# Two-layer transformer forward pass with sparse-attention, retention and recurrent mixers

A Trainium2 kernel in Tile, and a series of changes to it. Each change is traced through the code, then its result is given.

The kernel carries 256 tokens, held as two 128-row tiles `x0` and `x1`, through the norm, FFN and mixer phases that `emit` walks. Most weights are listed in `self.plan`, fetched ahead of use and split into high and low parts, and `mm3` multiplies them in three passes into one-bank PSUM tiles of the tags `ps`, `pq` and `px`. Work beside the projections is written as generators; `tick` and `need` step them in an order that `Meter` chooses by modelled engine times. Intermediate tiles share 38 slots of tag `u`, larger ones five slots of tag `kr`. Semaphores and slot waits are generated from the accesses to each tile.

## The inputs

The reference program's inputs, by name, type and shape:

~~~text
x: float32 [1, 256, 1024]
norm_ffn1: float32 [2, 1024]
w_ffn1_gate: float32 [2, 1024, 2816]
w_ffn1_up: float32 [2, 1024, 2816]
w_ffn1_down: float32 [2, 2816, 1024]
norm_mix: float32 [2, 1024]
w_in: float32 [2, 1024, 2840]
pos_ck: float32 [2, 32, 64]
w_ck1: float32 [2, 2048, 256]
w_ck2: float32 [2, 256, 64]
pos_cv: float32 [2, 32, 64]
w_cv1: float32 [2, 2048, 256]
w_cv2: float32 [2, 256, 64]
w_out: float32 [2, 1024, 1024]
norm_ffn2: float32 [2, 1024]
w_ffn2_gate: float32 [2, 1024, 2816]
w_ffn2_up: float32 [2, 1024, 2816]
w_ffn2_down: float32 [2, 2816, 1024]
norm_final: float32 [1024]
norm1_g_2: float32 [2, 1024]
w_in_2: float32 [2, 1024, 7424]
rw_mu_2: float32 [2, 1792]
rw_w0_2: float32 [2, 512]
rw_w_up_2: float32 [2, 64, 512]
rw_a0_2: float32 [2, 512]
rw_a_up_2: float32 [2, 64, 512]
rw_g_up_2: float32 [2, 128, 512]
rw_k_k_2: float32 [2, 512]
rw_k_a_2: float32 [2, 512]
rw_r_k_2: float32 [2, 8, 64]
rw_lnx_g_2: float32 [2, 8, 64]
rw_lnx_b_2: float32 [2, 8, 64]
sg_ln_g_2: float32 [2, 512]
sg_ln_b_2: float32 [2, 512]
sg_w_s_2: float32 [2, 4, 128, 128]
sg_b_2: float32 [2, 4, 128]
w_branch_2: float32 [2, 3, 512, 1024]
w_out_2: float32 [2, 1024, 1024]
norm2_g_2: float32 [2, 1024]
ffn_w_up_2: float32 [2, 1024, 5632]
ffn_conv_w_2: float32 [2, 3, 5632]
ffn_conv_b_2: float32 [2, 5632]
ffn_w_down_2: float32 [2, 2816, 1024]
final_g_2: float32 [1024]
~~~

## The kernel

This version passes the check below. Parts that the changes do not touch are left out, as marked.

~~~python
import math
from contextlib import ExitStack
import numpy as np
import concourse.bass as bass
import concourse.tile as tile
from concourse import mybir
F32 = mybir.dt.float32
F32R = mybir.dt.float32r
BF16 = mybir.dt.bfloat16
U32 = mybir.dt.uint32
AF = mybir.ActivationFunctionType
ALU = mybir.AluOpType
AX = mybir.AxisListType
P = 128
D = 1024
S = 256
NT = 2
DFF = 2816
DEPTH = 2
KD = D // P
EPS = 1e-6
GN_EPS = 64e-5
NEG = -1e30
BIG = 3.0e38
EM05 = math.exp(-0.5)
NORMS = ["norm_ffn1", "norm_mix", "norm_ffn2", "norm1_g_2", "norm2_g_2"]
# ... lines 27 to 66 left out
CST, COFF = constants()
UNIT = np.zeros((P, 16, 32), np.float32)
# ... lines 69 to 71 left out
def lay_out(inputs):
# ... lines 73 to 86 left out
    out["rows"] = np.concatenate(
        [a[n].reshape(DEPTH, -1) for n in ("rw_mu_2", "rw_w0_2", "rw_a0_2", "rw_k_k_2", "rw_k_a_2", "rw_r_k_2",
                                           "rw_lnx_g_2", "rw_lnx_b_2", "sg_ln_g_2", "sg_ln_b_2")], 1)
    for n in ("w_ffn1_gate", "w_ffn1_up", "w_ffn1_down", "w_in", "w_ck1", "w_ck2", "w_cv1", "w_cv2", "w_out",
              "w_ffn2_gate", "w_ffn2_up", "w_ffn2_down", "norm_final", "w_in_2", "rw_w_up_2", "rw_a_up_2",
              "rw_g_up_2", "w_branch_2", "w_out_2", "ffn_w_up_2", "ffn_w_down_2", "final_g_2"):
        out[n] = a[n]
    return {k: np.ascontiguousarray(v) for k, v in out.items()}
class Meter:
    def __init__(self):
        self.t = dict.fromkeys(("PE", "DVE", "ACT", "POOL", "SP"), 0.0)
        self.data, self.used, self.slot, self.cut, self.rings, self.last, self.func = {}, {}, {}, {}, {}, 0.0, None
    def new(self, tile, tag, bufs):
        ring = self.rings.setdefault(tag, [])
        if len(ring) >= bufs:
            self.slot[tile.tensor.name] = self.used.get(ring[-bufs], 0.0)
        ring.append(tile.tensor.name)
    def key(self, ap):
        name = ap.tensor.name
        div = self.cut.get(name)
        return name if div is None else (name, ap.offset // div % 2)
    def of(self, aps):
        return max((self.data.get(self.key(a), 0.0) for a in aps), default=0.0)
    def add(self, eng, op, args, kw):
        aps = [a for a in list(args) + list(kw.values()) if hasattr(a, "tensor") and hasattr(a, "free_size")]
        out = [a for a in (args[0] if args else kw.get("out"), kw.get("accum_out")) if a is not None]
        ins = [a for a in aps if all(a is not o for o in out)]
        start = max([self.t[eng]] + [self.data.get(self.key(a), 0.0) + 0.1 for a in ins]
                    + [self.slot.get(a.tensor.name, 0.0) for a in out])
        n = out[0].free_size()
        if op == "dma_start":
            self.t[eng] = start + (1.0 if eng == "POOL" else 0.05)
            end = start + n * out[0].partition_size() * 4e-6 / 0.35 + 2.0
        else:
            if eng == "PE":
                m = args[1].free_size()
                if op == "transpose":
                    cost = n / 1200
                elif args[2].dtype == F32:
                    cost = max(n, m) / 600 * (1.0 if m > 64 else 0.6 if m > 32 else 0.3)
                else:
                    cost = max(n, 2 * m) / 2400
                cost += 0.003
            elif eng == "DVE":
                cost = 0.07 + max(a.free_size() for a in aps) / 960
            elif eng == "ACT":
                cost = (0.02 if op == "copy" else 0.06) + n * 0.00092
                func = args[2] if len(args) > 2 else None
                if func not in (None, AF.Copy, AF.Identity, AF.Square, self.func):
                    if (self.func, func) not in ((AF.Tanh, AF.Sigmoid), (AF.Sigmoid, AF.Tanh)):
# ... lines 137 to 153 left out
    def __init__(self, engine, name, meter):
        self.engine, self.name, self.meter = engine, name, meter
    def __getattr__(self, op):
        f = getattr(self.engine, op)
        def call(*args, **kw):
            self.meter.add(self.name, op, args, kw)
            return f(*args, **kw)
        return call
class Engines:
    def __init__(self, nc, meter):
        for k, n in (("tensor", "PE"), ("vector", "DVE"), ("scalar", "ACT"), ("gpsimd", "POOL"), ("sync", "SP")):
            setattr(self, k, Metered(getattr(nc, k), n, meter))
class Task:
    def __init__(self, gen, rank):
        self.gen, self.rank = gen, rank
        self.ready = 0.0
        self.cond = None
ROWS = {"mu": 0, "w0": 1792, "a0": 2304, "k_k": 2816, "k_a": 3328, "r_k": 3840, "lnx_g": 4352, "lnx_b": 4864,
        "ln_g": 5376, "ln_b": 5888}
RET, SG, GATE = 1792, 3328, 4352
NUNIT = 38
NRAW, NSPLIT, AHEAD, PACE = 5, 6, 3, 1.0
class Builder:
    def __init__(self, tc, ctx, A, out):
        self.tc, self.A, self.out = tc, A, out
        self.meter = Meter()
        nc = self.nc = Engines(tc.nc, self.meter)
        self.cp = ctx.enter_context(tc.tile_pool(name="cp", bufs=1))
        self.wp = ctx.enter_context(tc.tile_pool(name="wp", bufs=NRAW))
        self.up = ctx.enter_context(tc.tile_pool(name="up", bufs=5))
        self.sp = ctx.enter_context(tc.tile_pool(name="sp", bufs=1))
        self.pp = ctx.enter_context(tc.tile_pool(name="pp", bufs=8, space=bass.MemoryType.PSUM))
        self.dp = ctx.enter_context(tc.tile_pool(name="dp", bufs=2, space=bass.MemoryType.DRAM))
        self.tasks = []
        self.plan, self.dma_next, self.split_next, self.take_next, self.freed, self.lagged = [], 0, 0, 0, 0, 0
        self.raws, self.parts = {}, {}
        self.halves = [2, 2]
    def constants(self):
        nc, A = self.nc, self.A
        self.x = [self.cp.tile([P, D], F32, name=f"x{t}") for t in range(NT)]
        for x in self.x:
            self.meter.cut[x.tensor.name] = 512
        self.ident = self.cp.tile([P, P], F32, name="ident")
        self.gains = self.cp.tile([P, len(NORMS) * DEPTH * KD], F32, name="gains")
        self.cst = self.cp.tile([P, CST.shape[1] - P], F32, name="cst")
        self.mh = self.cp.tile([P, 8], F32, name="mh")
        self.dbd = self.cp.tile([P, 16, P], F32, name="dbd")
# ... lines 201 to 210 left out
        def rest():
            yield lambda: self.take_next >= 4
            nc.scalar.dma_start(self.cst, A["cst"][:, P:])
        self.begin(rest(), 0)
    def begin(self, gen, rank=0):
        self.tasks.append(Task(gen, rank))
        self.tasks.sort(key=lambda x: x.rank)
# ... lines 218 to 238 left out
    def tick(self, limit=3.0):
        m = self.meter
        end = m.t["PE"] + limit
        between = any(x.rank < 0 for x in self.tasks)
        if not between:
            self.fetch(self.lagged)
        while m.t["PE"] < end:
            late = m.t["DVE"] > m.t["PE"] + 5.0
            task = next((x for x in self.runnable() if x.ready <= m.t["PE"] and not (late and x.rank > 2)), None)
            if task is None:
                break
            self.step(task)
        if between:
            self.fetch(self.lagged, PACE)
        self.lagged = self.freed
    def need(self, cond):
        while not cond():
            r = self.runnable()
            now = self.meter.t["PE"]
            self.step(next((x for x in r if x.ready <= now), None) or min(r, key=lambda x: x.ready))
    def join(self):
        self.need(lambda: not self.tasks)
    def c(self, name):
        o, n = COFF[name]
        return self.cst[:, o - P:o - P + n]
    def u(self, name, dt=F32, n=512):
        t = self.up.tile([P, n], dt, tag="u", bufs=NUNIT, name=name)
        return t
    def ps(self, name, tag="px"):
        bufs = 4 if tag == "px" else 2
        t = self.pp.tile([P, 512], F32, tag=tag, bufs=bufs, name=name)
        self.meter.new(t, tag, bufs)
        return t
    def small(self, name, n, bufs=4):
        return self.sp.tile([P, n], F32, tag=f"{name}", bufs=bufs, name=name)
    def bcast(self, ap, n):
        return bass.AP(tensor=ap.tensor, offset=ap.offset, ap=[[0, P], [1, n]])
    def row(self, l, name, n=512, o=0):
        t = self.u(f"row_{name}")
        self.nc.sync.dma_start(t[:, :n], self.bcast(self.A["rows"][l, ROWS[name] + o:ROWS[name] + o + n], n))
        return t
    def fetch(self, freed, pace=BIG):
        nc = self.nc
        while True:
            did = False
            if self.dma_next < len(self.plan) and self.dma_next < self.split_next + NRAW:
                ap, k, n = self.plan[self.dma_next]
                raw = self.wp.tile([P, 1024], F32, tag="raw", bufs=NRAW, name="raw")
# ... lines 287 to 293 left out
            if (i < self.dma_next and i < self.take_next + AHEAD and i < freed + NSPLIT
# ... lines 295 to 298 left out
                h = self.wp.tile([P, 1024], F32R, tag="wh", bufs=NSPLIT, name="wh")
                lo = self.wp.tile([P, 1024], F32R, tag="wl", bufs=NSPLIT, name="wl")
# ... lines 301 to 310 left out
    def take(self, k, n):
        i = self.take_next
        assert self.plan[i][1:] == (k, n)
        while i not in self.parts:
            self.fetch(max(self.lagged, i + 1 - NSPLIT))
        self.take_next += 1
        return self.parts.pop(i)
    def free(self):
        self.freed += 1
    def proj_plan(self, w, r0, kn, c0, n):
        per = max(1, 1024 // n)
        for k0 in range(0, kn, per):
            kk = min(per, kn - k0)
            self.plan.append((self.rows_of(w, r0 + k0 * P, kk, c0, n), kk, n))
    def accum_plan(self, w, r0, kn):
        for k in range(kn):
            self.plan.append((self.rows_of(w, r0 + k * P, 1, 0, D), 1, D))
    def rows_of(self, w, r0, k, c0, n):
        return w[r0:r0 + k * P, c0:c0 + n].rearrange("(k p) f -> p k f", p=P)
    def mm3(self, out, ah, al, bh, bl, first, last):
        mm = self.nc.tensor.matmul
        mm(out, ah, bh, start=first, stop=False)
        mm(out, ah, bl, start=False, stop=False)
        mm(out, al, bh, start=False, stop=last)
    def proj(self, xT, kn, n, evac, tag="ps", head=False):
        ps = [self.ps(f"pj{t}", tag) for t in range(NT)]
        per = max(1, 1024 // n)
        first = min(NSPLIT - 1, kn // per) if head else 1
        if head:
            self.need(lambda: self.ready_xT[0])
        k0 = 0
        while k0 < kn:
            W = []
            for t in range(NT):
                k = k0
                for i in range(first):
                    kk = min(per, kn - k)
                    if t == 0:
                        W.append(self.take(kk, n))
                    wh, wl = W[i]
                    for j in range(kk):
                        ah, al = xT(k, t)
                        self.mm3(ps[t][:, :n], ah, al, wh[:, j], wl[:, j], k == 0, k == kn - 1)
                        k += 1
                        if t == NT - 1 and j == kk - 1:
                            self.free()
                        if k == kn:
                            evac(t, ps[t])
                        self.tick()
            k0, first = k, 1
    def accum(self, hT, kn, after, scale=1.0, tail=NSPLIT - 1):
        acc = [None, None]
        W = {}
        def mm(k, t, bs=(0, 1)):
            ah, al = hT(k, t)
            if acc[t] is None:
                acc[t] = [self.ps(f"acc{t}{b}", ("ps", "pq")[t]) for b in range(2)]
            wh, wl = W[k]
            for b in bs:
                c = slice(b * 512, (b + 1) * 512)
                self.mm3(acc[t][b], ah, al, wh[:, 0, c], wl[:, 0, c], k == 0, k == kn - 1)
                if t == NT - 1 and b == 1:
                    self.free()
                self.tick()
        for k in range(kn - tail):
            W[k] = self.take(1, D)
            for t in range(NT):
                mm(k, t)
        for t in range(NT):
            self.halves[t] = 0
        for k in range(kn - tail, kn):
            W[k] = self.take(1, D)
            mm(k, 0)
        for b in range(2):
            self.residual(0, b, acc[0][b], scale)
        after(0)
        after(1)
        for b in range(2):
            for k in range(kn - tail, kn):
                mm(k, 1, (b,))
            self.residual(1, b, acc[1][b], scale)
    def rstd_of(self, ss, n, eps, cols=1):
# ... lines 393 to 397 left out
        return r[:, :cols]
    def half(self, t, b):
        return self.x[t][:, b * 512:(b + 1) * 512]
    def have(self, t, b):
        yield lambda: self.halves[t] > b
        yield [self.half(t, b)]
# ... lines 404 to 413 left out
    def new_xT(self):
        self.xh = self.cp.tile([P, KD, NT, P], F32R, tag="xh", name="xh")
        self.xl = self.cp.tile([P, KD, NT, P], F32R, tag="xl", name="xl")
# ... lines 417 to 420 left out
    def norm(self, t, gi, scaled=False):
        nc = self.nc
        F = "p (k f) -> p k f"
# ... lines 424 to 448 left out
        if not scaled:
            yield
            self.rstd[t] = yield from self.mean_sq(t)
    def xT(self, k, t):
        self.need(lambda: self.ready_xT[t])
        return self.xh[:, k, t], self.xl[:, k, t]
# ... lines 455 to 469 left out
    def ffn(self, after):
        nc = self.nc
        hT = {}
        def turn(h, s, t, n):
            yield [h]
            hT[s // 512, t] = yield from self.turned("hT", h, n)
        for s in range(0, DFF, 512):
            n = min(512, DFF - s)
            sg = {}
            def gate(t, p):
                sg[t] = self.u("sg")
                nc.scalar.activation(sg[t][:, :n], p[:, :n], AF.Silu, scale=self.rstd[t])
            def up(t, p):
                h = self.u("h")
                nc.vector.scalar_tensor_tensor(h[:, :n], p[:, :n], self.rstd[t], sg[t][:, :n], ALU.mult, ALU.mult)
                self.begin(turn(h, s, t, n))
            self.proj(self.xT, KD, n, gate, "ps", s == 0)
            self.proj(self.xT, KD, n, up, "pq")
        def get(k, t):
            self.need(lambda: (k // 4, t) in hT)
            h, lo = hT[k // 4, t]
            return h[:, k % 4], lo[:, k % 4]
        self.accum(get, DFF // P, after, 0.5)
# ... lines 493 to 503 left out
        def tab(o, n):
            return r[:, None, o:o + n].to_broadcast([P, nh, n])
# ... lines 506 to 511 left out
    def transpose4(self, name, src):
        pt = self.ps("pt")
        for k in range(4):
            self.nc.tensor.transpose(pt[:, k * P:(k + 1) * P], src[:, k * P:(k + 1) * P], self.ident)
        o = self.u(name)
        self.nc.scalar.copy(o, pt)
        return o.rearrange("p (k f) -> p k f", f=P)
    def attend(self, jobs, place, factor, fresh):
        nc = self.nc
        sms, pes, ptss = {}, {}, {}
        for i in range(len(jobs) + 4):
            if i >= 4:
                t, j, units = jobs[i - 4]
                n = t + 1
                pts = ptss.pop(i - 4)
                for e in range(2):
                    for kb in range(n):
                        for u in range(2):
                            k = e * n + kb
                            nc.tensor.matmul(place(t, j, u, e), units[u][1](e, kb), pts[u][:, k * P:(k + 1) * P],
                                             start=fresh and kb == 0, stop=kb == n - 1 and (fresh or e == 1),
                                             skip_group_check=True)
            if 1 <= i <= len(jobs):
                t, j, units = jobs[i - 1]
                w = P * (t + 1)
                pes[i - 1] = []
                sums = self.small("sums", 4)
                for u, (sm, mn) in enumerate(sms.pop(i - 1)):
                    pe = self.u("pe")
                    for e in range(2):
                        c = slice(e * w, (e + 1) * w)
                        nc.scalar.activation(pe[:, c], sm[:, c], AF.Exp, scale=-1.0, bias=mn[:, e:e + 1],
                                             accum_out=sums[:, 2 * u + e:2 * u + e + 1])
                    pes[i - 1].append(pe)
                pes[i - 1].append(sums)
            if i < len(jobs):
                t, j, units = jobs[i]
                w = P * (t + 1)
                mask = self.c("cmask")[:, 256 - w:256]
# ... lines 551 to 570 left out
            if 3 <= i <= len(jobs) + 2:
                t, j, units = jobs[i - 3]
                ptss[i - 3] = []
                for pe in pes.pop(i - 3)[:2]:
# ... lines 575 to 579 left out
                    nc.scalar.copy(pts[:, :n * P], pt[:, :n * P])
                    ptss[i - 3].append(pts)
            yield
    def mixer1_plan(self, l):
        for c0, n in ((512, 512), (1024, 280), (0, 512), (1816, 512), (1304, 512), (2328, 512)):
            self.proj_plan(self.A["w_in"][l], 0, KD, c0, n)
        self.accum_plan(self.A["w_out"][l], 0, KD)
    def mixer1(self, l, after):
        nc, A = self.nc, self.A
        H64 = "p (h d) -> p h d"
        def group(name, n=512, m=None, then=None):
            r = []
            def evac(t, ps):
                r.append(self.u(name))
                nc.scalar.activation(r[t][:, :m or n], ps[:, :m or n], AF.Copy, scale=self.rstd[t])
                if then is not None:
                    then(t, ps, r[t])
            self.proj(self.xT, KD, n, evac, "pq" if name == "kv2" else "ps", name == "kv1")
            return r
        cT = [self.u("cT").rearrange("p (j g n) -> p j g n", j=16, g=2) for i in range(2)]
        pos = self.small("pos", 32, 2)
        nc.gpsimd.dma_start(pos, A["pos"][:, l * 32:(l + 1) * 32])
        for i in range(2):
            nc.gpsimd.memset(cT[i][:, 8:16, :, 15:16], 0.0)
        gt = []
        def gates(t, ps, kv):
            g = self.small("gate", 24, 2)
            nc.scalar.activation(g, ps[:, 256:280], AF.Sigmoid, scale=self.rstd[t])
            gt.append(g.rearrange("p (h c) -> p h c", c=3))
        wk = self.u("wk")[:, :256].rearrange("p (a z d) -> p a z d", a=2, z=2)
        wv = self.u("wv")[:, :128].rearrange("p (a d) -> p a d", a=2)
        for z in range(2):
            nc.gpsimd.dma_start(wk[:, :, z], A["w_ck2"][l].rearrange("(a p) d -> p a d", p=P))
        nc.gpsimd.dma_start(wv, A["w_cv2"][l].rearrange("(a p) d -> p a d", p=P))
        cds, kds = [], []
        def twice(o, src, n):
            nc.gpsimd.tensor_copy(o, src.rearrange(H64, d=64)[:, :, None, :].to_broadcast([P, n, 2, 64]))
        def doubled(t, ps, kv):
            cds.append(self.u("cd").rearrange("p (a z d) -> p a z d", z=2, d=64))
            twice(cds[t], kv[:, 0:256], 4)
        kv1 = group("kv1", then=doubled)
        kc, vc, qT, kh, kl, qst = [], [], [], [], [], {}
        oT = {}
        def keys():
            self.load_wc(l, 5, 8)
            for t in range(NT):
                yield [cds[t]]
                pt = self.ps("pt")
                for k in range(4):
                    nc.tensor.transpose(pt[:, k * P:(k + 1) * P], cds[t][:, k].rearrange("p z d -> p (z d)"), self.ident)
                pv = pt.rearrange("p (i g n j z) -> p i z j g n", i=2, g=2, n=8, z=2)
                for i in range(2):
                    for z in range(2):
                        r = slice(z * 64, (z + 1) * 64)
                        for hf in range(2):
                            n0 = 1 if hf and t == 0 else 0
                            o = cT[i][r, hf * 8:hf * 8 + 8, :, 8 * t + n0 - hf:8 * t + 8 - hf]
                            at = pos[r, i * 16 + hf * 8:i * 16 + hf * 8 + 8, None, None].to_broadcast([64, 8, 2, 8 - n0])
                            nc.vector.tensor_tensor(o, pv[r, i, z, :, :, n0:], at, ALU.add)
                yield
            yield from self.compress(cT, wk, wv, kc, vc)
        self.begin(keys())
        kv2 = group("kv2", 280, 256, gates)
        for t in range(NT):
            kds.append(self.u("kd").rearrange("p (a z d) -> p a z d", z=2, d=64))
            for e, src in enumerate((kv1[t][:, 256:384], kv2[t][:, 0:128])):
                self.rope(src.rearrange(H64, d=64), t, "rope1", 2, 16)
                twice(kds[t][:, 2 * e:2 * e + 2], src, 2)
        qs = group("qn")
        def vs(e, kb, g):
            return kv1[kb][:, 384 + g * 64:448 + g * 64] if e == 0 else kv2[kb][:, 128 + g * 64:192 + g * 64]
        def stacked(t, hf):
            qi = self.u("qi", F32R).rearrange("p (h z d) -> p h z d", z=2, d=64)
            q = qs[t][:, hf * 256:(hf + 1) * 256].rearrange(H64, d=64)
            nc.scalar.copy(qi[:, :, 0], q)
            yield
            nc.vector.tensor_tensor(qi[:, :, 1], q, qi[:, :, 0].bitcast(F32), ALU.subtract)
            yield
            pt = self.ps("pt")
# ... lines 659 to 671 left out
        def nsa():
# ... lines 673 to 692 left out
            out = {}
            def out_of(t):
                if t not in out:
                    out[t] = self.ps("pv", "pq")
                return out[t]
            def unit(t, h):
                g = h // 4
                def score(ps, w):
                    q = qst[t, g][:, h % 4]
                    nc.tensor.matmul(ps[:, :2 * w], q, kh[g][:, :, 0:t + 1], start=True, stop=False)
                    nc.tensor.matmul(ps[:, :2 * w], q, kl[g][:, :, 0:t + 1], start=False, stop=True)
                return score, lambda e, kb: vs(e, kb, g)
            def factor(t, j, r, sums):
                nc.vector.reciprocal(r, sums)
                r2 = r.rearrange("p (u e) -> p u e", e=2)
                nc.vector.tensor_tensor(r2, r2, gt[t][:, 2 * j:2 * j + 2, 1:3], ALU.mult)
            jobs = [(t, j, [unit(t, 2 * j), unit(t, 2 * j + 1)]) for t in range(NT) for j in range(4)]
            cmp = self.compressed(qT, kc, vc, gt, out_of)
            n = 0
            def place(t, j, u, e):
                return out_of(t)[64 * u:64 * u + 64, j * P:(j + 1) * P]
            for y in self.attend(jobs, place, factor, False):
                yield y
                n += 1
# ... lines 717 to 720 left out
                if n == 3:
                    yield from cmp
                for t, at in ((0, 8), (1, 12)):
                    if n == at:
                        self.begin(split_oT(0, t, out[t]), 0)
        self.begin(nsa())
        km = group("km")
        for t in range(NT):
            self.rope(km[t].rearrange(H64, d=64), t, "rope1", 8, 16)
        qm = group("qm")
        for t in range(NT):
            self.rope(qm[t].rearrange(H64, d=64), t, "rope1", 8, 16)
        vm = group("vm")
        qmT, kmT = [], []
        def moba():
            yield lambda: (0, 1) in oT
            for t in range(NT):
                kmT.append(self.transpose4("kmT", km[t]))
                qmT.append(self.transpose4("qmT", qm[t]))
                yield
            out = {}
            def place(t, j, u, e):
                if t not in out:
                    out[t] = self.ps("pv", "px")
                return out[t][64 * u:64 * u + 64, (2 * j + e) * P:(2 * j + e + 1) * P]
            def unit(t, j, u):
                def score(ps, w):
                    b = slice(64 * u, 64 * u + 64)
                    for e in range(2):
                        for kb in range(t + 1):
                            nc.tensor.matmul(ps[:, e * w + kb * P:e * w + (kb + 1) * P], qmT[t][b, 2 * j + e],
                                             kmT[kb][b, 2 * j + e], start=True, stop=True)
                return score, lambda e, kb: vm[kb][:, (4 * j + 2 * e + u) * 64:(4 * j + 2 * e + u + 1) * 64]
            def factor(t, j, r, sums):
                nc.vector.reciprocal(r, sums)
            n = 0
            for y in self.attend([(t, j, [unit(t, j, u) for u in range(2)]) for t in range(NT) for j in range(2)],
                                 place, factor, True):
                yield y
                n += 1
                for t, at in ((0, 6), (1, 8)):
                    if n == at:
                        self.begin(split_oT(1, t, out[t]), 0)
        self.begin(moba())
        def get(k, t):
            self.need(lambda: (k // 4, t) in oT)
            h, lo = oT[k // 4, t]
            return h[:, k % 4], lo[:, k % 4]
        self.accum(get, KD, after, 1.0, 4)
    def load_wc(self, l, i0, i1):
        for n in range(i0, i1):
            q, i = divmod(n, 2)
            w = self.A[("w_ck1", "w_cv1")[i]][l, q * 512:(q + 1) * 512].rearrange("(k p) f -> p k f", p=P)
            if n < 5:
                c = self.up.tile([P, 4, 256], F32, tag="kr", name="wc")
                self.nc.sync.dma_start(c, w)
                self.wc.append([c[:, k] for k in range(4)])
            else:
                c = [self.u("wc").rearrange("p (k f) -> p k f", k=2) for _ in range(2)]
                for hf in range(2):
                    self.nc.sync.dma_start(c[hf], w[:, 2 * hf:2 * hf + 2])
                self.wc.append([c[k // 2][:, k % 2] for k in range(4)])
    def compress(self, cT, wk, wv, kc_out, vc_out):
        nc = self.nc
        loads = self.wc
        ph = self.ps("ph")
        for q in range(4):
            yield loads[2 * q] + loads[2 * q + 1]
            for k in (0, 2):
                for i in range(2):
                    for r in range(2):
                        jj = q * 4 + k + r
                        c = 32 * (2 * i + r)
                        nc.tensor.matmul(ph[c:c + 32, :256], cT[i][:, jj].rearrange("p g n -> p (g n)"),
                                         loads[2 * q + i][k + r], start=jj < 2, stop=jj >= 14, skip_group_check=True)
                if k == 0:
                    yield
        hs = self.u("hs")
        nc.scalar.copy(hs[:, :256], ph[:, :256])
        yield
        pt = self.ps("pt")
        for a in range(2):
            nc.tensor.matmul(pt[:, a * 64:(a + 1) * 64], hs[:, a * P:(a + 1) * P], self.c("pair"), start=True, stop=True)
        pv = pt[:, :P].rearrange("p (a i g n) -> p a i g n", a=2, i=2, g=2)
        hid = []
        for i, nrep in ((0, 1), (1, 4)):
            hk = self.u("hk")[:, :64 * nrep].rearrange("p (a g r n) -> p a g r n", a=2, g=2, r=nrep)
            for a in range(2):
                nc.scalar.activation(hk[:, a], pv[:, a, i, :, None].to_broadcast([P, 2, nrep, 16]), AF.Gelu_apprx_tanh)
            hid.append(hk.rearrange("p a g r n -> p a (g r n)"))
        yield
        pk = self.ps("pk")
        for a in range(2):
            nc.tensor.matmul(pk[:, 0:32], wk[:, a].rearrange("p z d -> p (z d)"), hid[0][:, a], start=a == 0, stop=a == 1)
        for a in range(2):
            nc.tensor.matmul(pk[:, 64:128], hid[1][:, a], wv[:, a], start=a == 0, stop=a == 1)
        kc = self.u("kc")[:, :64].rearrange("p (g z n) -> p g z n", g=2, z=2)
        nc.gpsimd.memset(kc, 0.0)
        for z in range(2):
            nc.vector.tensor_copy(kc[z * 64:(z + 1) * 64, :, z], pk[z * 64:(z + 1) * 64, 0:32].rearrange("p (g n) -> p g n", g=2))
        vc = self.u("vc")
        nc.vector.tensor_tensor(vc.rearrange("p (h d) -> p h d", d=64), pk[:, None, 64:128].to_broadcast([P, 8, 64]),
                                self.c("bmask")[:, :, None].to_broadcast([P, 8, 64]), ALU.mult)
        kc_out.append(kc)
        vc_out.append(vc)
        yield
    def compressed(self, qT, kc, vc, gt, out_of):
        nc = self.nc
        HN = "p (h n) -> p h n"
        es = []
        for t in range(NT):
            sc = self.ps("sc")
            for p in range(4):
                nc.tensor.matmul(sc[:, p * 32:(p + 1) * 32], qT[t][:, p], kc[0][:, p // 2].rearrange("p z n -> p (z n)"),
                                 start=True, stop=True)
            s = self.u("cs")[:, :P].rearrange(HN, n=16)
            neg = self.c("cneg")[:, None, t * 16:(t + 1) * 16].to_broadcast([P, 8, 16])
            one = self.c("c01")[:, None, t * 16:(t + 1) * 16].to_broadcast([P, 8, 16])
            nc.vector.scalar_tensor_tensor(s, sc[:, :P].rearrange(HN, n=16), 0.125, neg, ALU.mult, ALU.add)
            m = self.small("cm", 16, 2)
            nc.vector.tensor_reduce(m[:, :8], s, AX.X, ALU.max)
            nc.vector.tensor_tensor(s, s, m[:, :8, None].to_broadcast([P, 8, 16]), ALU.subtract)
            e = self.u("ce")
            ev = e[:, :P].rearrange(HN, n=16)
            nc.scalar.activation(ev, s, AF.Exp)
            nc.vector.tensor_tensor(ev, ev, one, ALU.mult)
            nc.vector.tensor_reduce(m[:, 8:16], ev, AX.X, ALU.add)
            nc.vector.tensor_scalar_max(m[:, 8:16], m[:, 8:16], 1.0)
            nc.vector.reciprocal(m[:, 0:8], m[:, 8:16])
            nc.vector.tensor_tensor(m[:, 0:8], m[:, 0:8], gt[t][:, :, 0], ALU.mult)
            nc.vector.tensor_tensor(ev, ev, m[:, 0:8, None].to_broadcast([P, 8, 16]), ALU.mult)
            es.append(e)
        yield
        eTs = []
        for t in range(NT):
            pt = self.ps("pt")
            nc.tensor.transpose(pt[:, :P], es[t][:, :P], self.ident)
            eT = self.u("eT")
            nc.scalar.copy(eT[:, :P], pt[:, :P])
            eTs.append(eT)
        yield
        for t in range(NT):
            for j in range(4):
                c = slice(j * P, (j + 1) * P)
                nc.tensor.matmul(out_of(t)[:, c], vc[0][:, c], eTs[t][:, :P], start=j == 0, stop=False,
                                 skip_group_check=True)
        yield
    def row_norm(self, t, g):
        r = yield from self.mean_sq(t)
        yield
        for b in range(2):
            xv = self.half(t, b)
            self.nc.vector.scalar_tensor_tensor(xv, xv, r, g[b], ALU.mult, ALU.mult)
    def gain_row(self, name):
        g = [self.u("grow") for _ in range(2)]
        for b in range(2):
            self.nc.sync.dma_start(g[b], self.bcast(self.A[name][b * 512:(b + 1) * 512], 512))
        return g
    def conv_plan(self, l):
        w = self.A["ffn_w_up_2"][l]
        for f0 in range(0, DFF // P, 2):
            for k0 in (0, 4):
                for half in range(2):
                    self.plan.append((self.rows_of(w, k0 * P, 4, half * DFF + f0 * P, 2 * P), 4, 2 * P))
        self.accum_plan(self.A["ffn_w_down_2"][l], 0, DFF // P)
    def conv_ffn(self, l, after):
        nc, A = self.nc, self.A
        cv = self.u("conv")[:, :176].rearrange("p (k j) -> p k j", j=4)
        nc.sync.dma_start(cv, A["conv"][l].rearrange("p (k j) -> p k j", j=4))
        nk = DFF // P
        hT = {}
        for f0 in range(0, nk, 2):
            tags = ("ps", "pq") if f0 % 4 else ("px", "px")
            ps = {(half, f): self.ps("cf", tags[half]) for half in range(2) for f in range(2)}
            for k0 in (0, 4):
                for half in range(2):
                    wh, wl = self.take(4, 2 * P)
                    for t in range(NT):
                        self.need(lambda: self.ready_xT[t])
                    for f in range(2):
                        c = slice(f * P, (f + 1) * P)
                        for k in range(4):
                            self.mm3(ps[half, f][:, :S], wh[:, k, c], wl[:, k, c],
                                     self.xh[:, k0 + k].rearrange("p t f -> p (t f)"),
                                     self.xl[:, k0 + k].rearrange("p t f -> p (t f)"), k0 + k == 0, k0 + k == KD - 1)
                            if f == 1 and k == 3:
                                self.free()
                            self.tick()
            for f in range(2):
                self.begin(self.conv_gate(f0 + f, [ps[half, f] for half in range(2)], cv, hT))
        def get(k, t):
            self.need(lambda: k in hT)
            return [hT[k][:, o + t * P:o + (t + 1) * P] for o in (0, S)]
        self.accum(get, nk, after)
    def conv_gate(self, k, ps, cv, hT):
        nc = self.nc
        cs = self.u("cs")
        for half in range(2):
            pr = cv[:, half * (DFF // P) + k]
            o, c = ps[half][:, :S], cs[:, half * S:(half + 1) * S]
            nc.scalar.activation(c, o, AF.Identity, scale=pr[:, 2:3], bias=pr[:, 3:4])
        yield
        for half in range(2):
            pr = cv[:, half * (DFF // P) + k]
            o, c = ps[half][:, :S], cs[:, half * S:(half + 1) * S]
            nc.vector.scalar_tensor_tensor(c[:, 1:], o[:, :-1], pr[:, 1:2], c[:, 1:], ALU.mult, ALU.add)
            nc.vector.scalar_tensor_tensor(c[:, 2:], o[:, :-2], pr[:, 0:1], c[:, 2:], ALU.mult, ALU.add)
        yield
        nc.scalar.activation(cs[:, :S], cs[:, :S], AF.Silu)
        yield
        nc.vector.tensor_tensor(cs[:, :S], cs[:, :S], cs[:, S:], ALU.mult)
        h = self.u("h", F32R)
        nc.scalar.copy(h[:, :S], cs[:, :S])
        yield
        nc.vector.tensor_tensor(h[:, S:], cs[:, :S], h[:, :S].bitcast(F32), ALU.subtract)
        hT[k] = h
    def scaled(self, name, ps, t, n=512, func=AF.Copy):
        o = self.u(name)
        self.nc.scalar.activation(o[:, :n], ps[:, :n], func, scale=self.rstd[t])
        return o
    def mixer2_plan(self, l):
        w_in, w_b = self.A["w_in_2"][l], self.A["w_branch_2"][l]
        def cols(c0, n=512):
            self.proj_plan(w_in, 0, KD, c0, n)
        def branch(b):
            for hf in range(2):
                self.proj_plan(w_b[b], 0, 4, hf * 512, 512)
# ... lines 948 to 950 left out
        for b in (1, 2, 0):
            cols(GATE + b * D)
            cols(GATE + b * D + 512)
            branch(b)
        self.accum_plan(self.A["w_out_2"][l], 0, KD)
    def shifted_mix(self, l, st, name, c0, n, eng):
        nc = self.nc
        p = []
        prev = [self.u("prev") for t in range(NT)]
        mu = self.row(l, "mu", n, c0)
        nc.gpsimd.memset(prev[0][0:1, :n], 0.0)
        def evac(t, ps):
            p.append(self.scaled(name, ps, t, n))
            nc.sync.dma_start(prev[t][1:P, :n], p[t][0:P - 1, :n])
            if t == 0:
                nc.sync.dma_start(prev[1][0:1, :n], p[0][P - 1:P, :n])
        self.proj(self.xT, KD, n, evac, "ps", name == "wag")
        def mix():
            for t in range(NT):
                yield [prev[t]]
                eng.tensor_tensor(prev[t][:, :n], prev[t][:, :n], p[t][:, :n], ALU.subtract)
                eng.tensor_tensor(prev[t][:, :n], prev[t][:, :n], mu[:, :n], ALU.mult)
                eng.tensor_tensor(p[t][:, :n], p[t][:, :n], prev[t][:, :n], ALU.add)
            yield
            st[name] = p
        self.begin(mix(), 0)
    def mixer2(self, l, after):
        nc, A = self.nc, self.A
        yT = {}
        def turn(b, t, y):
            yT[b, t] = yield from self.turned("yT", y)
        st = {}
        self.rw_init(l, st)
# ... lines 984 to 992 left out
        def group(name, func=AF.Copy):
            r = []
            self.proj(self.xT, KD, 512, lambda t, ps: r.append(self.scaled(name, ps, t, 512, func)))
            return r
# ... lines 997 to 1001 left out
        def gate(b, hf):
            gates[b, hf] = group("gate", AF.Sigmoid)
        def branch(b, hf):
            def get(kk, t):
                self.need(lambda: (b, t) in yT)
                h, lo = yT[b, t]
                return h[:, kk], lo[:, kk]
            def evac(t, ps):
                g = gates[b, hf][t]
                nc.vector.tensor_tensor(g, ps, g, ALU.mult)
                if (hf, t) in G:
                    nc.gpsimd.tensor_tensor(G[hf, t], G[hf, t], g, ALU.add)
                else:
                    G[hf, t] = g
            self.proj(get, 4, 512, evac)
        GT = {}
        def turn_g(hf):
            yield [G[hf, t] for t in range(NT)]
            for t in range(NT):
                GT[hf, t] = yield from self.turned("GT", G[hf, t])
# ... lines 1022 to 1028 left out
        def get(kk, t):
            self.need(lambda: (kk // 4, t) in GT)
            h, lo = GT[kk // 4, t]
            return h[:, kk % 4], lo[:, kk % 4]
        self.accum(get, KD, after, 1.0, 4)
    def retention(self, qk, rv, rg, done):
        nc = self.nc
        F = "p (k f) -> p k f"
# ... lines 1037 to 1127 left out
    def heads(self, ap):
        return ap.rearrange("p (h d) -> p h d", d=64)
    def wide(self, ap, n=8):
        return ap[:, :, None].to_broadcast([P, n, 64])
    def rw_init(self, l, st):
# ... lines 1133 to 1139 left out
        st["m"] = [self.up.tile([P, 8, P], F32, tag="kr", name="mrb") for t in range(NT)]
# ... lines 1141 to 1203 left out
    def rw_keys(self, l, st):
# ... lines 1205 to 1237 left out
        for t in range(NT):
            BT.append(self.transpose4("BT", bh[t]))
            x = self.up.tile([P, 4, 2, P], F32, tag="kr", name="kr")
# ... lines 1241 to 1246 left out
        F = "p (k f) -> p k f"
        sysd = self.dp.tile([4, 16, 32, 32], F32, name="sysd")
        Ld = self.u("Ld").rearrange("p (y f) -> p y f", f=32)
        off = {}
        def rest(t, par, pv):
            off[t, par] = self.u("Lo").rearrange(F, f=P)
            tt(off[t, par], pv, self.c("moff")[:, None].to_broadcast([P, 4, P]), ALU.mult)
# ... lines 1254 to 1273 left out
        Lc = self.up.tile([P, 32, 32], F32, tag="kr", name="Lc")
# ... lines 1275 to 1278 left out
        T = self.u("T").rearrange("p (c t) -> p c t", c=16)
# ... lines 1280 to 1320 left out
    def rw_products(self, l, st):
# ... lines 1322 to 1326 left out
        X, Y = [], []
# ... lines 1328 to 1348 left out
    def rw_chain(self, l, st, done):
# ... lines 1350 to 1363 left out
        invd = self.dp.tile([2, 4, 16, 16, 32], F32, name="invd")
# ... lines 1365 to 1460 left out
def emit(tc, A, out, upto=None):
    with ExitStack() as ctx:
# ... lines 1463 to 1478 left out
        def gain(i):
            if i < len(phases) and phases[i][0] == "norm":
                rows[i] = b.gain_row(phases[i][3])
        def before(i, t):
# ... lines 1483 to 1485 left out
            if i == len(phases):
# ... lines 1487 to 1489 left out
                return
            kind, l, gi, w = phases[i]
            yield from b.norm(t, gi, kind == "conv")
        def enter(i, t):
            if t == 0 and any(ph[0] != "norm" for ph in phases[i:]):
                b.new_xT()
            b.begin(before(i, t), -1 - i)
        gain(0)
        b.fetch(-NSPLIT)
        for t in range(NT):
            enter(0, t)
        for i, (kind, l, gi, w) in enumerate(phases):
            gain(i + 1)
            if i + 1 < len(phases) and phases[i + 1][0] == "mix1" or kind == "mix1" and i == 0:
                b.wc = []
                b.load_wc(phases[i + 1][1] if kind != "mix1" else l, 0, 5)
            after = lambda t: enter(i + 1, t)
            if kind == "ffn":
                b.ffn(after)
            elif kind == "mix1":
                b.mixer1(l, after)
            elif kind == "mix2":
                b.mixer2(l, after)
            elif kind == "conv":
                b.conv_ffn(l, after)
        b.join()
def kernel(**inputs):
    import concourse.bacc as bacc
    from concourse.bass_utils import run_bass_kernel_spmd
    arrays = lay_out(inputs)
    nc = bacc.Bacc("TRN2", target_bir_lowering=False, num_devices=1)
    A = {
        k: nc.dram_tensor(k, v.shape, mybir.dt.from_np(v.dtype), kind="ExternalInput").ap() for k, v in arrays.items()
    }
    out = nc.dram_tensor("out", (S, D), F32, kind="ExternalOutput").ap()
# ... lines 1525 to 1529 left out
~~~

## The check

Each version is built for the chip and then run in the instruction-level simulator with its race detector on. The run must end, and the outputs must be finite and agree with the reference within bounds. A version can fail by a data race (a PSUM bank conflict among them), a semaphore race, a deadlock, NaN or inf, wrong values, a read of memory that it has not written, or a refusal by the build. The simulator fills memory that was never written with NaN and refuses most reads of bytes that still belong to an earlier tile. Tile gives a tile its slot at its first write; tiles of one tag take their slots in the order in which the code first writes them, while other ready work may be reordered; a deadlock over slots is found when the kernel is built.

## Change 1, to the kernel above

~~~diff
--- before.py
+++ after.py
@@ -594,7 +594,7 @@
                 nc.scalar.activation(r[t][:, :m or n], ps[:, :m or n], AF.Copy, scale=self.rstd[t])
                 if then is not None:
                     then(t, ps, r[t])
-            self.proj(self.xT, KD, n, evac, "pq" if name == "kv2" else "ps", name == "kv1")
+            self.proj(self.xT, KD, n, evac, "ps", name == "kv1")
             return r
         cT = [self.u("cT").rearrange("p (j g n) -> p j g n", j=16, g=2) for i in range(2)]
         pos = self.small("pos", 32, 2)
@@ -606,11 +606,6 @@
             g = self.small("gate", 24, 2)
             nc.scalar.activation(g, ps[:, 256:280], AF.Sigmoid, scale=self.rstd[t])
             gt.append(g.rearrange("p (h c) -> p h c", c=3))
-        wk = self.u("wk")[:, :256].rearrange("p (a z d) -> p a z d", a=2, z=2)
-        wv = self.u("wv")[:, :128].rearrange("p (a d) -> p a d", a=2)
-        for z in range(2):
-            nc.gpsimd.dma_start(wk[:, :, z], A["w_ck2"][l].rearrange("(a p) d -> p a d", p=P))
-        nc.gpsimd.dma_start(wv, A["w_cv2"][l].rearrange("(a p) d -> p a d", p=P))
         cds, kds = [], []
         def twice(o, src, n):
             nc.gpsimd.tensor_copy(o, src.rearrange(H64, d=64)[:, :, None, :].to_broadcast([P, n, 2, 64]))
@@ -621,7 +616,6 @@
         kc, vc, qT, kh, kl, qst = [], [], [], [], [], {}
         oT = {}
         def keys():
-            self.load_wc(l, 5, 8)
             for t in range(NT):
                 yield [cds[t]]
                 pt = self.ps("pt")
@@ -637,7 +631,7 @@
                             at = pos[r, i * 16 + hf * 8:i * 16 + hf * 8 + 8, None, None].to_broadcast([64, 8, 2, 8 - n0])
                             nc.vector.tensor_tensor(o, pv[r, i, z, :, :, n0:], at, ALU.add)
                 yield
-            yield from self.compress(cT, wk, wv, kc, vc)
+            yield from self.compress(l, cT, kc, vc)
         self.begin(keys())
         kv2 = group("kv2", 280, 256, gates)
         for t in range(NT):
@@ -767,34 +761,35 @@
             h, lo = oT[k // 4, t]
             return h[:, k % 4], lo[:, k % 4]
         self.accum(get, KD, after, 1.0, 4)
-    def load_wc(self, l, i0, i1):
-        for n in range(i0, i1):
-            q, i = divmod(n, 2)
-            w = self.A[("w_ck1", "w_cv1")[i]][l, q * 512:(q + 1) * 512].rearrange("(k p) f -> p k f", p=P)
-            if n < 5:
-                c = self.up.tile([P, 4, 256], F32, tag="kr", name="wc")
-                self.nc.sync.dma_start(c, w)
-                self.wc.append([c[:, k] for k in range(4)])
-            else:
-                c = [self.u("wc").rearrange("p (k f) -> p k f", k=2) for _ in range(2)]
-                for hf in range(2):
-                    self.nc.sync.dma_start(c[hf], w[:, 2 * hf:2 * hf + 2])
-                self.wc.append([c[k // 2][:, k % 2] for k in range(4)])
-    def compress(self, cT, wk, wv, kc_out, vc_out):
-        nc = self.nc
+    def load_wc(self, l):
+        q, i = divmod(len(self.wc), 2)
+        if q < 4:
+            c = self.up.tile([P, 4, 256], F32, tag="kr", name="wc")
+            w = self.A[("w_ck1", "w_cv1")[i]][l, q * 512:(q + 1) * 512]
+            self.nc.sync.dma_start(c, w.rearrange("(k p) f -> p k f", p=P))
+            self.wc.append(c)
+    def compress(self, l, cT, kc_out, vc_out):
+        nc, A = self.nc, self.A
+        wk = self.u("wk")[:, :256].rearrange("p (a z d) -> p a z d", a=2, z=2)
+        wv = self.u("wv")[:, :128].rearrange("p (a d) -> p a d", a=2)
+        for z in range(2):
+            nc.gpsimd.dma_start(wk[:, :, z], A["w_ck2"][l].rearrange("(a p) d -> p a d", p=P))
+        nc.gpsimd.dma_start(wv, A["w_cv2"][l].rearrange("(a p) d -> p a d", p=P))
         loads = self.wc
         ph = self.ps("ph")
         for q in range(4):
-            yield loads[2 * q] + loads[2 * q + 1]
+            yield [loads[2 * q], loads[2 * q + 1]]
             for k in (0, 2):
                 for i in range(2):
                     for r in range(2):
                         jj = q * 4 + k + r
                         c = 32 * (2 * i + r)
                         nc.tensor.matmul(ph[c:c + 32, :256], cT[i][:, jj].rearrange("p g n -> p (g n)"),
-                                         loads[2 * q + i][k + r], start=jj < 2, stop=jj >= 14, skip_group_check=True)
+                                         loads[2 * q + i][:, k + r], start=jj < 2, stop=jj >= 14, skip_group_check=True)
                 if k == 0:
                     yield
+            for _ in range(2):
+                self.load_wc(l)
         hs = self.u("hs")
         nc.scalar.copy(hs[:, :256], ph[:, :256])
         yield
@@ -1502,7 +1497,8 @@
             gain(i + 1)
             if i + 1 < len(phases) and phases[i + 1][0] == "mix1" or kind == "mix1" and i == 0:
                 b.wc = []
-                b.load_wc(phases[i + 1][1] if kind != "mix1" else l, 0, 5)
+                for _ in range(3):
+                    b.load_wc(phases[i + 1][1] if kind != "mix1" else l)
             after = lambda t: enter(i + 1, t)
             if kind == "ffn":
                 b.ffn(after)
~~~

The change moves the allocation and loads of `wk` and `wv` into `compress`, loads every `wc` block into a `kr` tile, three ahead and the rest between steps of `q`, and projects `kv2` through `ps`. Two things are to be checked: whether each `loads` entry is issued and has a `kr` slot before `compress` uses it, and whether `wk` and `wv` obtain `u` slots without a circular wait.

`emit` calls `load_wc` three times, so `self.wc` starts with entries 0 to 2. `loads = self.wc` is that same list, and after each `q` the loop `for _ in range(2):` appends up to two more, until `if q < 4:` fails at length 8. Step `q` needs indices up to 1, 3, 5 and 7 and finds lengths 3, 5, 7 and 8. Tag `kr` has five slots. Entries 5 and 6 are issued after the matmuls that read entries 0 and 1, entry 7 after those of entry 2, and none of these readers needs a later entry. Every load gets a slot.

`wk` and `wv` are written by DMAs that read only DRAM, and their readers, the `pk` matmuls, follow in the same generator. A circle would need `u` filled by tiles that wait for `compress`. Of the tiles printed in `mixer1`, `cT`, `kv1`, `kv2`, `kd`, `qn`, `km`, `qm` and `vm` may be held until after `compress` starts, two each, 16 of 38; `cd` ends at the transposes before `compress`. The kernel above, which passes, held `wk`, `wv` and six `wc` halves at this point; here the six halves have left the tag, so fewer slots are asked for.

`kv2` reuses the two `ps` slots once `kv1`'s `evac` activations have read them.

Verdict: it passes the check.

Result: the version passed the check.

## Change 2, on top of change 1

~~~diff
--- before.py
+++ after.py
@@ -524,13 +524,18 @@
                 t, j, units = jobs[i - 4]
                 n = t + 1
                 pts = ptss.pop(i - 4)
-                for e in range(2):
-                    for kb in range(n):
-                        for u in range(2):
+                todo = []
+                for u in range(2):
+                    for e in range(2):
+                        for kb in range(n):
+                            o = place(t, 2 * j + u, e) if fresh else place(t, j, u)
                             k = e * n + kb
-                            nc.tensor.matmul(place(t, j, u, e), units[u][1](e, kb), pts[u][:, k * P:(k + 1) * P],
-                                             start=fresh and kb == 0, stop=kb == n - 1 and (fresh or e == 1),
-                                             skip_group_check=True)
+                            first = fresh and kb == 0
+                            last = kb == n - 1 and (fresh or e == 1)
+                            todo.append(((u, kb, e) if fresh else (e, kb, u), o, units[u][1](e, kb),
+                                         pts[u][:, k * P:(k + 1) * P], first, last))
+                for _, o, v, w, first, last in sorted(todo, key=lambda x: x[0]):
+                    nc.tensor.matmul(o, v, w, start=first, stop=last, skip_group_check=True)
             if 1 <= i <= len(jobs):
                 t, j, units = jobs[i - 1]
                 w = P * (t + 1)
@@ -703,8 +708,8 @@
             jobs = [(t, j, [unit(t, 2 * j), unit(t, 2 * j + 1)]) for t in range(NT) for j in range(4)]
             cmp = self.compressed(qT, kc, vc, gt, out_of)
             n = 0
-            def place(t, j, u, e):
-                return out_of(t)[64 * u:64 * u + 64, j * P:(j + 1) * P]
+            def place(t, j, x):
+                return out_of(t)[64 * x:64 * x + 64, j * P:(j + 1) * P]
             for y in self.attend(jobs, place, factor, False):
                 yield y
                 n += 1
@@ -733,22 +738,22 @@
                 qmT.append(self.transpose4("qmT", qm[t]))
                 yield
             out = {}
-            def place(t, j, u, e):
+            def place(t, j, x):
                 if t not in out:
                     out[t] = self.ps("pv", "px")
-                return out[t][64 * u:64 * u + 64, (2 * j + e) * P:(2 * j + e + 1) * P]
-            def unit(t, j, u):
+                return out[t][64 * x:64 * x + 64, j * P:(j + 1) * P]
+            def unit(t, j):
                 def score(ps, w):
-                    b = slice(64 * u, 64 * u + 64)
                     for e in range(2):
+                        b = 64 * e
                         for kb in range(t + 1):
-                            nc.tensor.matmul(ps[:, e * w + kb * P:e * w + (kb + 1) * P], qmT[t][b, 2 * j + e],
-                                             kmT[kb][b, 2 * j + e], start=True, stop=True)
-                return score, lambda e, kb: vm[kb][:, (4 * j + 2 * e + u) * 64:(4 * j + 2 * e + u + 1) * 64]
+                            nc.tensor.matmul(ps[:, e * w + kb * P:e * w + (kb + 1) * P], qmT[t][b:b + 64, j],
+                                             kmT[kb][b:b + 64, j], start=True, stop=True)
+                return score, lambda e, kb: vm[kb][:, (2 * j + e) * 64:(2 * j + e + 1) * 64]
             def factor(t, j, r, sums):
                 nc.vector.reciprocal(r, sums)
             n = 0
-            for y in self.attend([(t, j, [unit(t, j, u) for u in range(2)]) for t in range(NT) for j in range(2)],
+            for y in self.attend([(t, j, [unit(t, 2 * j), unit(t, 2 * j + 1)]) for t in range(NT) for j in range(2)],
                                  place, factor, True):
                 yield y
                 n += 1
~~~

The change regroups `moba` so that a unit is one 128-column block with `e` selecting its partition half, and makes `attend` collect its value matmuls in `todo` and sort them. Two things are to be checked: whether `score` may write one `ps` tile from both partition halves of `qmT` and `kmT`, and whether each sum in `todo` ends before another start clears its written bits.

`score` sets `b = 64 * e`, so the stationary operand `qmT[t][b:b + 64, j]` starts at partition 0 for `e` 0 and at partition 64 for `e` 1. These are two row tiles of the PE array. In the first job `t` is 0 and `w` is 128: the two matmuls write columns 0 to 127 and 128 to 255 of one `ps` tile, which is one bank. Each has 128 stationary columns, so both write all four quadrants.

The columns are disjoint, and nothing between the two PE instructions makes the second wait for the first. The Trainium skill's "PSUM — Partial Sum Buffer" states that different row tiles may not write one bank and quadrant together, that software must order them, and that a chip raises a collision error. This is a data race.

In `todo` the fresh key is `(u, kb, e)`. All `kb` of one `u` precede the next `u`, and the two `e` write partitions 0 to 63 and 64 to 127, which are different quadrants. Each sum ends before another start clears its bits. Without `fresh` nothing starts. That place holds; the race in `score` remains.

Verdict: it fails with a data race.

Result: the version failed with a data race.

~~~text
PsumBankConflict: PSUM bank conflict (core 0): PE WRITE(sc_2850) and the earlier PE WRITE(sc_2850) both use PSUM bank 4, partitions 0-31, and nothing orders them: the earlier instruction is PE instruction #1466 and engine PE is only synchronized with PE instructions through #1445. PSUM collision: two Tensor Engine matmuls from different row tiles (stationary operands at SBUF partitions 0 and 64, tiling mode 64x128) write the same PSUM bank quadrant (partitions 0-127 and 0-127) without ordering. The PE array runs different row tiles of one tiling mode concurrently; on trn2 this is NRT error 1004 (PSUM_COLLISION) at 4 or more fp32 columns per matmul and silently wrong sums at 1-2 columns. Order the two with a semaphore wait, or put them on different banks. (neuron-cc's scheduler fences such pairs, in a pass concourse does not run; Tile serializes the accesses to each PSUM bank.)
[cut]
~~~

## Change 3, on top of change 1

~~~diff
--- before.py
+++ after.py
@@ -857,7 +857,7 @@
         for t in range(NT):
             for j in range(4):
                 c = slice(j * P, (j + 1) * P)
-                nc.tensor.matmul(out_of(t)[:, c], vc[0][:, c], eTs[t][:, :P], start=j == 0, stop=False,
+                nc.tensor.matmul(out_of(t)[:, c], vc[0][:, c], eTs[t][:, :P], start=True, stop=False,
                                  skip_group_check=True)
         yield
     def row_norm(self, t, g):
~~~

The change sets `start=True` on all four column-block matmuls per `t` in `compressed`, where only `j == 0` had it. Two things are to be checked: whether the written bits of every column block of `out_of(t)` are still set when `attend` adds to it with `start=False`, and whether `nsa` runs `cmp` to its end before `attend` issues its first matmul into `out_of(t)`.

`vc[0][:, c]` gives 128 stationary columns, so each of the four matmuls writes all 128 partitions of `out_of(t)`, one bank of tag `pq`. The Trainium skill's "PSUM — Partial Sum Buffer" states that a starting matmul clears the written bits of the whole 2 KiB bank over the quadrants it writes, and leaves the data. Starts at `j` 0, 1, 2 and 3 each clear what the earlier ones set. After `j` 3 only columns 384 to 511 have set bits.

`attend` runs with `fresh` false, so `start=fresh and kb == 0` never starts. For `j` 0, 1 and 2 the matmul of `e` 0 and `kb` 0 finds clear bits in both partition halves and overwrites the compressed product; the later ones add. For both `t`, three of four column blocks lose that branch.

`nsa` runs `yield from cmp` at `n == 3`, after `attend` has finished `i` 2, while its value matmuls stand under `if i >= 4:`. So `cmp` ends first and that order holds. Nothing raises an error for this, and the wrong sums reach the output.

Verdict: it gives wrong values.

Result: the version gave wrong values.

~~~text
output 0 (1, 256, 1024): relative error 6.646e-01 (under 2e-2 is asked for); farthest at (0, 151, 512): 0.7165334820747375 for -2.9875597953796387
~~~
